# A change to a kernel

A Trainium2 kernel in Tile for eight cores. Each change is traced through the code before it is run; then its result is given, and at the end why.

## The inputs

From the reference program:

~~~python
D_MODEL = 1024
BATCH = 1
SEQ = 2048
DEPTH = 2
CTX_LEN = 256
GRID_W = 64
MIX = D_MODEL
BRANCH_W = MIX // 4
Q_BLOCK = 128
ROPE_THETA = 10000.0
EPS = 1e-6
DA_HEADS = 4
DA_QK = BRANCH_W // (2 * DA_HEADS)
DA_V = BRANCH_W // DA_HEADS
GQ_HEADS = 4
GQ_KV_HEADS = 2
GQ_HD = BRANCH_W // GQ_HEADS
SG_GROUPS = 4
SG_CHUNK = 128
GLA_HEADS = 4
GLA_DV = BRANCH_W // GLA_HEADS
GLA_DK = GLA_DV // 2
GLA_RANK = 16
GLA_NORMALIZER = 16.0
GLA_CHUNK = 32
IN_SIZES = (
    DA_HEADS * 2 * DA_QK, DA_HEADS * 2 * DA_QK, DA_HEADS * DA_V, BRANCH_W,
    GQ_HEADS * GQ_HD, GQ_KV_HEADS * GQ_HD, GQ_KV_HEADS * GQ_HD, BRANCH_W,
    BRANCH_W, BRANCH_W, BRANCH_W,
    GLA_HEADS * GLA_DK, GLA_HEADS * GLA_DK, GLA_HEADS * GLA_DV, BRANCH_W,
    GLA_RANK, GLA_RANK,
)
P_IN = sum(IN_SIZES)
kernel_name = "hybrid_parallel_heads_flow_backbone"
~~~

The reference program's inputs, by name, type and shape, before any split over the cores:

~~~text
x: bfloat16 [1, 2048, 1024]
c: bfloat16 [1, 1024]
ctx: bfloat16 [1, 256, 1024]
c_ctx: bfloat16 [1024]
ada_w: bfloat16 [2, 1024, 3072]
ada_b: bfloat16 [2, 3072]
norm_g: bfloat16 [2, 1024]
w_in: bfloat16 [2, 1024, 3360]
da_lq1: bfloat16 [2, 32]
da_lk1: bfloat16 [2, 32]
da_lq2: bfloat16 [2, 32]
da_lk2: bfloat16 [2, 32]
da_subln_g: bfloat16 [2, 64]
gq_qnorm_g: bfloat16 [2, 64]
gq_knorm_g: bfloat16 [2, 64]
sg_ln_g: bfloat16 [2, 256]
sg_ln_b: bfloat16 [2, 256]
sg_w: bfloat16 [2, 4, 128, 128]
sg_b: bfloat16 [2, 4, 128]
gla_w2_f: bfloat16 [2, 16, 128]
gla_b_f: bfloat16 [2, 128]
gla_w2_b: bfloat16 [2, 16, 128]
gla_b_b: bfloat16 [2, 128]
gla_norm_g: bfloat16 [2, 64]
w_out: bfloat16 [2, 1024, 1024]
final_norm_g: bfloat16 [1024]
~~~

## The kernel

This version passes the check below. Parts that the changes do not touch are left out, as marked.

~~~python
import math
import ml_dtypes
import numpy as np
import concourse.bass as bass
from concourse import mybir
F32 = mybir.dt.float32
F16 = mybir.dt.float16
BF = mybir.dt.bfloat16
ACTF = mybir.ActivationFunctionType
ALU = mybir.AluOpType
AX = mybir.AxisListType
GROUPS = [list(range(8))]
EPS = 1e-6
WAY8 = ("core_a", "core_b", "hbm")
def input_shard_spec():
    return {
        "x": (None, WAY8, None),
        "ctx": (None, WAY8, None),
        "ada_w": (None, None, WAY8),
        "ada_b": (None, WAY8),
    }
def _tables():
    def angles(dim):
        h = dim // 2
        inv = (10000.0 ** (-np.arange(0, h, 2, dtype=np.float32) / np.float32(h))).astype(np.float32)
        tok = np.arange(2048)
        rows = (tok // 64).astype(np.float32)
        cols = (tok % 64).astype(np.float32)
        ang = np.zeros((dim, 2048), np.float32)
        nf = h // 2
        for d in range(dim):
            pos = rows if d < h else cols
            ang[d] = pos * inv[(d % h) % nf]
        return ang
    def rot(dim):
        h = dim // 2
        nf = h // 2
        r = np.zeros((128, 128), np.float32)
        for b in range(128 // dim):
            for half in range(2):
                for i in range(nf):
                    a = b * dim + half * h + i
                    c = a + nf
                    r[c, a] = -1.0
                    r[a, c] = 1.0
        return r
    trig = np.zeros((8, 128, 4, 288), np.float32)
    for k, dim in enumerate((32, 64)):
        ang = np.tile(angles(dim), (128 // dim, 1))
# ... lines 50 to 90 left out
OFF = dict(aq=0, ak=256, av=512, az=768, bq=1024, bk=1280, bv=1408, bz=1536, cu=1792, cv=2048,
           cz=2304, dq=2560, dk=2688, dv=2816, dz=3072, dr=3328)
WGROUPS = dict(k3=((256, 512), (1280, 1408)), v3=((512, 768), (1408, 1536)), cv=((2048, 2304),),
               aq=((0, 256),), bq=((1024, 1280),), dqk=((2560, 2816),), dzr=((3072, 3360),), dv=((2816, 3072),),
               z1=((768, 1024), (1536, 1664)), z2=((1664, 1792), (2304, 2560)), cu=((1792, 2048),))
WTAG = dict(z1="k3", z2="v3", cu="cv")
def kernel(tc, ins, outs):
    nc = tc.nc
    V, S, G, T = nc.vector, nc.scalar, nc.gpsimd, nc.tensor
    out = outs[0]
    trig_np, seg_np, m16_np, gmask_np, bd_np, scan_np = _tables()
    trig_d = nc.inline_tensor(trig_np, name="trigtab")
    seg_d = nc.inline_tensor(seg_np, name="segtab")
    m16_d = nc.inline_tensor(m16_np, name="m16tab")
    gm_d = nc.inline_tensor(gmask_np, name="gmasktab")
    bd_d = nc.inline_tensor(bd_np, name="bdtab")
    scan_d = nc.inline_tensor(scan_np, name="scantab")
    S.preload_act_table_set("natural_log_exp_and_others")
    pid = nc.sync.partition_id()
    from contextlib import ExitStack
    ET = mybir.EngineType
    with ExitStack() as es:
        cp = es.enter_context(tc.sbuf_pool(name="const", bufs=1))
        wk = es.enter_context(tc.sbuf_pool(name="work", bufs=2))
        pb = es.enter_context(tc.psum_pool(name="pb", bufs=3))
        pw = es.enter_context(tc.psum_pool(name="pw", bufs=1))
        pv = es.enter_context(tc.psum_pool(name="pv", bufs=1))
        es.enter_context(tc.manual_schedule(engines={ET.PE, ET.Activation, ET.DVE, ET.Pool, ET.SP}))
        def wt(shape, dt=F32):
            return pw.tile(shape, dt, name="wt", tag="w")
        def ot(shape, dt=F32):
            return pv.tile(shape, dt, name="ot", tag="o")
        def bt():
            return pb.tile([128, 2, 512], F32, name="bt", tag="b")
        m16 = cp.tile([128, 9, 128], F16, name="m16")
        ident = m16[:, 0, :]
        NR = 72
        Kg = cp.tile([128, 8, 6, 288], F16, name="Kg")
        vec = cp.tile([128, 128], BF, name="vec")
        V.memset(vec[:], 0.0)
        xtok = wk.tile([128, 2, 1024], BF, name="xtok", tag="gl", bufs=1)
        ctok = wk.tile([32, 1024], BF, name="ctok", tag="SS", bufs=1)
        adaw = cp.tile([128, 2, 8, 384], BF, name="adaw", tag="Vg")
        nc.sync.dma_start(out=m16[:, 0, :], in_=m16_d[0])
        nc.sync.dma_start(out=vec[0:8, :], in_=ins["c"][0].rearrange("(a b) -> a b", b=128))
        nc.sync.dma_start(out=vec[8:16, :], in_=ins["c_ctx"].rearrange("(a b) -> a b", b=128))
        nc.sync.dma_start(out=vec[40:46, :], in_=ins["ada_b"].rearrange("l (a b) -> (l a) b", b=128))
        nc.sync.dma_start(out=vec[16:32, :], in_=ins["norm_g"].rearrange("l (a b) -> (l a) b", b=128))
        nc.sync.dma_start(out=vec[32:40, :], in_=ins["final_norm_g"].rearrange("(a b) -> a b", b=128))
        nc.sync.dma_start(out=xtok[:], in_=ins["x"][0].rearrange("(t p) d -> p t d", p=128))
        nc.sync.dma_start(out=adaw[:, 0], in_=ins["ada_w"][0].rearrange("(k p) c -> p k c", p=128))
        nc.sync.dma_start(out=ctok[:], in_=ins["ctx"][0])
        nc.sync.dma_start(out=adaw[:, 1], in_=ins["ada_w"][1].rearrange("(k p) c -> p k c", p=128))
        identb = cp.tile([128, 128], BF, name="identb")
        V.tensor_copy(identb[:], ident)
        wtiles = {}
        def load_w(l, names, gate=False):
            src = ins["w_in"][l].rearrange("(k p) c -> p k c", p=128)
            for nm in names:
                parts = WGROUPS[nm]
                n = sum(b - a for a, b in parts)
                t = cp.tile([128, 8, n], BF, name="w_" + nm, tag="w_" + WTAG.get(nm, nm))
                if gate:
                    G.memset(t[0:1, 0, 0:1], 0.0)
                o = 0
                for a, b in parts:
                    nc.sync.dma_start(out=t[:, :, o:o + b - a], in_=src[:, :, a:b])
                    for c in range(a, b, 32):
                        wtiles[(l, c)] = (t, o + c - a)
                    o += b - a
        def wcol(l, c0, n):
            t, o = wtiles[(l, c0)]
            return lambda k: t[:, k, o:o + n]
        trig = cp.tile([128, 4, 288], F32, name="trig")
        segm = cp.tile([128, 2, 8], F32, name="segm")
        gmask = cp.tile([128, 2, 128], F16, name="gmask")
        scanm = cp.tile([128, 592], BF, name="scanm")
        w2 = cp.tile([32, 2, 2, 128], BF, name="w2")
        V.memset(w2[:], 0.0)
        lamv = wk.tile([128, 4, 64], BF, name="lamv", tag="oa", bufs=1)
        lnv = cp.tile([128, 2, 2, 256], BF, name="lnv")
        sgb = cp.tile([1, 2, 4, 128], BF, name="sgb")
        sgbc = cp.tile([1, 4, 32], BF, name="sgbc")
        sgw = wk.tile([128, 2, 4, 128], BF, name="sgw", tag="dall", bufs=1)
        sgwc = cp.tile([32, 4, 128], BF, name="sgwc")
        onesb = cp.tile([128, 128], BF, name="onesb")
        V.memset(onesb[:], 1.0)
        epst = cp.tile([128, 1], F32, name="epst")
        V.memset(epst[:], EPS)
        onesf = cp.tile([128, 16], F32, name="onesf")
        V.memset(onesf[:], 1.0)
        bdb = cp.tile([128, 128], BF, name="bdb")
# ... lines 183 to 185 left out
        def late_loads():
            load_w(0, ("cv",), gate=True)
            for i, nm in enumerate(("sg_ln_g", "sg_ln_b")):
                nc.sync.dma_start(out=lnv[:, :, i, :], in_=ins[nm][:].unsqueeze(0).broadcast_to([128, 2, 256]))
            for i, nm in enumerate(("da_lq1", "da_lk1", "da_lq2", "da_lk2")):
                nc.sync.dma_start(out=lamv[:, i, :],
                                  in_=ins[nm].rearrange("l d -> (l d)").unsqueeze(0).broadcast_to([128, 64]))
            nc.sync.dma_start(out=sgw[:], in_=ins["sg_w"].rearrange("l g i j -> i l g j"))
            nc.sync.dma_start(out=sgb[:], in_=ins["sg_b"][:].unsqueeze(0))
            own = (pid % 4) * 32
            nc.sync.dma_start(out=sgwc[:], in_=ins["sg_w"][0][:, bass.ds(own, 32), :].rearrange("g i j -> i g j"))
            nc.sync.dma_start(out=sgbc[:], in_=ins["sg_b"][0:1, :, bass.ds(own, 32)])
            nc.sync.dma_start(out=gmask[:], in_=gm_d[:])
            nc.sync.dma_start(out=segm[:], in_=seg_d[bass.ds(pid, 1)].rearrange("a p b f -> (a p) b f"))
        kgf = Kg[:].rearrange("p r u f -> p (r u f)").bitcast(F32)
        one2 = float(np.array([1.0, 1.0], np.float16).view(np.float32)[0])
        G.memset(kgf[:, 3456:6912], one2)
        vecT = cp.tile([128, NR], F32, name="vecT")
        def vec_part(r0, r1, d0):
            vps = ot([128, NR], BF)
            T.transpose(vps[:, 0:r1 - r0], vec[r0:r1, :], identb[r0:r1, r0:r1])
            V.tensor_copy(vecT[:, d0:d0 + r1 - r0], vps[:, 0:r1 - r0])
        vec_part(0, 48, 0)
        sce = cp.tile([128, 16], F32, name="sce")
        S.activation(sce[:], vecT[:, 0:16], ACTF.Abs)
        S.activation(sce[:], sce[:], ACTF.Exp, scale=-1.0)
        S.activation(sce[:], sce[:], ACTF.Ln, bias=1.0)
        V.scalar_tensor_tensor(out=sce[:], in0=vecT[:, 0:16], scalar=0.0, in1=sce[:], op0=ALU.min, op1=ALU.subtract)
        S.activation(sce[:], sce[:], ACTF.Exp)
        sc16 = cp.tile([128, 8, 2], F16, name="sc16")
        V.tensor_tensor(out=sc16[:].rearrange("p k v -> p v k"), in0=vecT[:, 0:16].rearrange("p (v k) -> p v k", v=2),
                        in1=sce[:].rearrange("p (v k) -> p v k", v=2), op=ALU.mult)
        xT = cp.tile([128, 8, 288], F32, name="xT")
        sq = wk.tile([128, 8, 288], BF, name="sq", tag="sz", bufs=1)
        def sq_step(c, n):
            S.activation(sq[:, c, 0:n], xT[:, c, 0:n], ACTF.Square)
        def ones_step(ps, c, n):
            T.matmul(ps[:, 0:n], lhsT=onesb[:], rhs=sq[:, c, 0:n], start=(c == 0), stop=(c == 7))
        def rstd_fin(ps, n):
            r = wk.tile([128, 288], F32, name="rstd", tag="grs", bufs=1)
            S.activation(r[:, 0:n], ps[:, 0:n], ACTF.Ln, scale=1.0 / 1024, bias=epst[:])
            S.activation(r[:, 0:n], r[:, 0:n], ACTF.Exp, scale=-0.5)
            return r
        msend = cp.tile([128, 2, 6], F32, name="msend")
        def mod_part(l):
            mps = wt([128, 3, 2])
            for j in range(3):
                for k in range(8):
                    T.matmul(mps[:, j, :], lhsT=adaw[:, l, k, j * 128:(j + 1) * 128], rhs=sc16[:, k, :],
                             start=(k == 0), stop=(k == 7))
            V.tensor_tensor(out=msend[:, l].rearrange("p (a v) -> p a v", v=2), in0=mps[:],
                            in1=vecT[:, 40 + 3 * l:43 + 3 * l].unsqueeze(2).broadcast_to([128, 3, 2]), op=ALU.add)
        mall = cp.tile([128, 2, 8, 6], F32, name="mall")
        modv = cp.tile([128, 2, 24, 2], F32, name="modv")
        amul = cp.tile([128, 2, 8, 2], F32, name="amul")
        def mod_fin(l):
            V.tensor_copy(modv[:, l].rearrange("p (r j) v -> p r (j v)", r=8), mall[:, l])
            for v in range(2):
                V.scalar_tensor_tensor(out=amul[:, l, :, v], in0=modv[:, l, 8:16, v], scalar=1.0,
                                       in1=vecT[:, 16 + 8 * l:24 + 8 * l], op0=ALU.add, op1=ALU.mult)
        def warm(n):
            b = bt()
            for i in range(n):
                T.matmul(b[:, i % 2, :], lhsT=m16[:, 0, :], rhs=Kg[:, 0, 0:2, 0:256], start=True, stop=True)
        mod_block = ExitStack()
        mod_part(0)
        cc = mod_block.enter_context(tc.collective(replica_groups=GROUPS, shared_outs=[mall[:, 0]], sems=1))
        cc.remote_dma_broadcast_einops(mall[:, 0], msend[:, 0], remote_sem=cc.sems[0], repeat="R p f -> S p R f")
        load_w(0, ("k3",), gate=True)
        nc.sync.dma_start(out=m16[:, 1:9, :], in_=m16_d[1:9].rearrange("a p f -> p a f"))
        nc.sync.dma_start(out=trig[:], in_=trig_d[bass.ds(pid, 1)].rearrange("a p b f -> (a p) b f"))
        load_w(0, ("v3",))
        for i, nm in enumerate(("da_subln_g", "gq_qnorm_g", "gq_knorm_g", "gla_norm_g")):
            nc.sync.dma_start(out=vec[64 + 2 * i:66 + 2 * i, :].rearrange("l (h d) -> l h d", h=2),
                              in_=ins[nm][:].unsqueeze(1).broadcast_to([2, 2, 64]))
        nc.sync.dma_start(out=vec[72:74, :], in_=ins["gla_b_f"][:])
        nc.sync.dma_start(out=vec[74:76, :], in_=ins["gla_b_b"][:])
        load_w(0, ("bq", "aq", "dzr", "dqk"))
        nc.sync.dma_start(out=scanm[:], in_=scan_d[:])
        for d, nm in enumerate(("gla_w2_f", "gla_w2_b")):
            nc.sync.dma_start(out=w2[16 * d:16 * d + 16, :, d, :], in_=ins[nm].rearrange("l a b -> a l b"))
        load_w(0, ("dv",))
        V.memset(kgf[:, 0:3456], one2)
        pss = ot([128, 288])
        for c2 in range(4):
            b = bt()
            for i in range(2):
                c = 2 * c2 + i
                bb = b[:, i, 0:144].bitcast(BF)
                for t in range(2):
                    T.transpose(bb[:, t * 128:(t + 1) * 128], xtok[:, t, c * 128:(c + 1) * 128], identb[:])
                T.transpose(bb[:, 256:288], ctok[:, c * 128:(c + 1) * 128], identb[0:32, 0:32])
            V.tensor_copy(xT[:, 2 * c2:2 * c2 + 2, :], b[:, :, 0:144].bitcast(BF))
            for i in range(2):
                sq_step(2 * c2 + i, 288)
        mod_part(1)
        for c in range(8):
            ones_step(pss, c, 288)
        rs = rstd_fin(pss, 288)
        warm(9)
        kps = cp.tile([128, 6, 288], F16, name="kps")
        vsend = cp.tile([128, 2, 6, 65], F16, name="vsend")
        G.memset(vsend[:, :, :, 64:65], 1.0)
        vcs = cp.tile([32, 390], F16, name="vcs")
        vns = cp.tile([32, 256], F16, name="vns")
        G.memset(vcs[:].rearrange("p (u e) -> p u e", e=65)[:, :, 64:65], 1.0)
        Kc = cp.tile([128, 6, 256], F16, name="Kc")
        Vg = cp.tile([128, 8, 2, 390], F16, name="Vg", tag="Vg")
        Vc = cp.tile([128, 2, 390], F16, name="Vc")
        qda = cp.tile([128, 4, 288], F16, name="qda")
        qgq = cp.tile([128, 2, 2, 288], F16, name="qgq")
        mt = [cp.tile([128, 3, 128], F16, name=f"mt{u}") for u in range(4)]
        mt = [mt[0], mt[1], mt[0], mt[1], mt[2], mt[3]]
        vcd = [nc.dram_tensor(f"vcd{l}", [8, 32, 390], F16) for l in range(2)]
        vnd = nc.dram_tensor("vnd", [8, 32, 256], F16)
        sbd = cp.tile([128, 2, 8, 4, 64], F16, name="sbd")
        sinbd = cp.tile([128, 2, 2, 4, 64], F16, name="sinbd")
        qeb = cp.tile([128, 2, 4, 288], BF, name="qeb")
        neglam = cp.tile([128, 2], F32, name="neglam")
        sgwT = cp.tile([128, 2, 4, 128], F16, name="sgwT")
        sgwcT = cp.tile([128, 4, 32], F16, name="sgwcT")
        subg = cp.tile([128, 2], F32, name="subg")
        def late_compute(take, free):
            lamt = wk.tile([128, 2, 2, 32], F32, name="lamt", tag="t1")
# ... lines 310 to 312 left out
            lams = cp.tile([128, 2, 2], F32, name="lams")
            V.tensor_reduce(out=lams[:], in_=lamt[:], axis=AX.X, op=ALU.add)
            yield
            S.activation(lams[:], lams[:], ACTF.Exp)
            yield
            for l in range(2):
                li = 0.8 - 0.6 * math.exp(-0.3 * l)
                V.scalar_tensor_tensor(out=neglam[:, l:l + 1], in0=lams[:, 1, l:l + 1], scalar=-li,
                                       in1=lams[:, 0, l:l + 1], op0=ALU.add, op1=ALU.subtract)
                V.tensor_scalar(out=subg[:, l:l + 1], in0=vecT[:, 48 + l:49 + l], scalar1=1.0 - li, scalar2=None,
                                op0=ALU.mult)
                yield from take()
                ps = wt([128, 4, 128], BF)
                for g in range(4):
                    T.transpose(ps[:, g, :], sgw[:, l, g, :], identb[:])
                yield
                V.tensor_copy(sgwT[:, l], ps[:])
                free()
            yield from take()
            ps = wt([128, 4, 32], BF)
            for g in range(4):
                T.transpose(ps[:, g, :], sgwc[:, g, :], identb[0:32, 0:32])
            yield
            V.tensor_copy(sgwcT[:], ps[:])
            free()
            yield
        cc.wait_inc(cc.sems[0], 16, acquire=[mall[:, 0]])
        mod_block.close()
        mod_fin(0)
        for l in range(2):
            ctxq = l == 0
            NQ = 288 if ctxq else 256
            TT = 3 if ctxq else 2
            def proj(ps_ap, c0, n1):
                wf = wcol(l, c0, 128)
                for k in range(8):
                    T.matmul(ps_ap, lhsT=wf(k), rhs=hT[:, k, 0:n1], start=(k == 0), stop=(k == 7))
            def proj_tok(ps_ap, t, c0, n):
                wf = wcol(l, c0, n)
                t0, tn = (t * 128, 128) if t < 2 else (256, 32)
                for k in range(8):
                    T.matmul(ps_ap, lhsT=hT[:, k, t0:t0 + tn], rhs=wf(k), start=(k == 0), stop=(k == 7))
            hT = wk.tile([128, 8, 288], F16, name="hT", tag="hT", bufs=1)
            cmp_ = wk.tile([128, 8, 32], F32, name="cmp", tag="oa", bufs=1)
# ... lines 357 to 360 left out
            for c in range(8):
                tmp = wk.tile([128, 288], F32, name="htmp", tag="t1")
# ... lines 363 to 365 left out
            def trig_mul(eng, src, k, n):
                xc = wk.tile([128, 2, 288], F16, name="xcs", bufs=2)
                eng.tensor_tensor(out=xc[:, 0, 0:n], in0=src, in1=trig[:, 2 * k, 0:n], op=ALU.mult)
                eng.tensor_tensor(out=xc[:, 1, 0:n], in0=src, in1=trig[:, 2 * k + 1, 0:n], op=ALU.mult)
                return xc
            def perm_mm(b, xc, base, n):
                for i in range(2):
                    for w in range(2):
                        T.matmul(b[:, i, 0:n], lhsT=m16[:, base + 2 * w + i, :], rhs=xc[:, w, 0:n],
                                 start=(w == 0), stop=(w == 1))
            def gq_rms(ps, n):
                gs = wk.tile([128, 288], BF, name="gsq")
                S.activation(gs[:, 0:n], ps[:, 0:n], ACTF.Square)
                return gs
            def gq_scale(ps, gs, n, gcol):
                ss = ot([128, 288])
                T.matmul(ss[:, 0:n], lhsT=bdb[:], rhs=gs[:, 0:n], start=True, stop=True)
                r = wk.tile([128, 288], F32, name="grs", tag="grs", bufs=1)
                S.activation(r[:, 0:n], ss[:, 0:n], ACTF.Ln, scale=1.0 / 64, bias=epst[:])
                S.activation(r[:, 0:n], r[:, 0:n], ACTF.Exp, scale=-0.5)
                xr = wk.tile([128, 288], F32, name="xr", tag="t1")
                V.scalar_tensor_tensor(out=xr[:, 0:n], in0=ps[:, 0:n], scalar=vecT[:, gcol:gcol + 1], in1=r[:, 0:n],
                                       op0=ALU.mult, op1=ALU.mult)
                return xr
# ... lines 390 to 400 left out
            A = bt()
# ... lines 402 to 405 left out
            B = bt()
# ... lines 407 to 424 left out
            vn = wk.tile([128, 3, 256], F16, name="vn", bufs=1)
            def sgu_norm(ps, t):
                tn = 128 if t < 2 else 32
                st = wk.tile([128, 6], F32, name="bnst", bufs=3)
                mv = wk.tile([128, 2], F32, name="bnmv", bufs=3)
# ... lines 430 to 432 left out
                rr = wk.tile([128, 1], F32, name="lnr", bufs=3)
# ... lines 434 to 436 left out
                vt = wk.tile([128, 256], F32, name="lnt", tag="t1")
# ... lines 438 to 443 left out
            END = object()
            def together(gens):
                gens = list(gens)
                while gens:
                    gens = [g for g in gens if next(g, END) is not END]
                    yield
            def vn_loads():
                if ctxq:
                    vnc = box["vnc"] = wk.tile([128, 256], F16, name="vnc", bufs=1)
                    nc.sync.dma_start(out=vnc[:], in_=vnd[bass.ds((pid // 4) * 4, 4)].rearrange("r t f -> (r t) f"))
            wo = []
            def wo_loads():
                for hf in range(4):
                    wtl = cp.tile([128, 2, 1024], BF, name="wo", tag="w_" + ("dqk", "dv", "aq", "bq")[hf])
                    nc.sync.dma_start(out=wtl[:],
                                      in_=ins["w_out"][l].rearrange("(k p) c -> p k c", p=128)[:, 2 * hf:2 * hf + 2, :])
                    wo.append(wtl[:, 0, :])
                    wo.append(wtl[:, 1, :])
                if l == 0:
                    load_w(1, ("k3", "v3", "cv"))
            sz = wk.tile([128, 8, 288], F16, name="sz", tag="sz", bufs=1)
            ytok = wk.tile([128, 3, 8, 64], F16, name="ytok", bufs=1)
            dall = wk.tile([128, 3, 4, 64], F16, name="dall", tag="dall", bufs=1)
            lock = [True]
            def take():
                while lock[0]:
                    yield
                lock[0] = True
            def free():
                lock[0] = False
            def head_rms(src, p, n, dst):
                sq_ = wk.tile([128, 4, 64], F32, name="hsq", bufs=1)
                ss = wk.tile([128, 4], F32, name="hss", bufs=4)
                G.tensor_tensor(out=sq_[0:p, 0:n], in0=src, in1=src, op=ALU.mult)
                yield
                V.tensor_reduce(out=ss[0:p, 0:n], in_=sq_[0:p, 0:n], axis=AX.X, op=ALU.add)
                yield
                S.activation(ss[0:p, 0:n], ss[0:p, 0:n], ACTF.Ln, scale=1.0 / 64, bias=epst[0:p])
                S.activation(ss[0:p, 0:n], ss[0:p, 0:n], ACTF.Exp, scale=-0.5)
                yield
                G.tensor_tensor(out=dst, in0=src, in1=ss[0:p, 0:n].unsqueeze(2).broadcast_to([p, n, 64]), op=ALU.mult)
            def to_yT(src, c, gsc):
                while "yT" not in box:
                    yield
# ... lines 488 to 501 left out
            def fill_gla1():
                qT = wk.tile([128, 288], F32, name="qT", bufs=1)
                kT = wk.tile([128, 288], F32, name="kT", tag="kT", bufs=1)
                r16 = wk.tile([32, 288], F16, name="r16", tag="gsq")
                R = bt()
# ... lines 507 to 510 left out
                A = bt()
# ... lines 512 to 515 left out
                gx = wk.tile([128, 2, 2, 288], F32, name="gx", tag="gx", bufs=1)
                gt_ = gx[:, 0]
                ga = wk.tile([128, 2, 288], F32, name="ga", bufs=1)
                W = bt()
# ... lines 520 to 528 left out
                vtok = wk.tile([128, 3, 256], F16, name="vtok", bufs=1)
                B = bt()
# ... lines 531 to 533 left out
                B = bt()
# ... lines 535 to 538 left out
                P = gx[:, 1].rearrange("p d (c i) -> p d c i", i=32)
# ... lines 540 to 542 left out
                CL = wk.tile([128, 2, 9], F32, name="CL", bufs=1)
# ... lines 544 to 548 left out
                D = wk.tile([128, 18, 32], F32, name="gD", tag="ga", bufs=1)
# ... lines 550 to 552 left out
                kl = wk.tile([128, 2, 288], F16, name="kl", bufs=1)
                kb = kT[:].unsqueeze(1).broadcast_to([128, 2, 288])
                qb = qT[:].unsqueeze(1).broadcast_to([128, 2, 288])
                E = wk.tile([128, 2, 288], F32, name="gE", tag="gE", bufs=2)
                S.activation(E[:], D[:].rearrange("p (d c) i -> p d (c i)", d=2), ACTF.Exp, scale=1.0 / 16)
                DC = wk.tile([128, 2, 9], F32, name="DC", bufs=1)
                S.activation(DC[:], CL[:], ACTF.Exp, scale=1.0 / 16)
                I8 = wk.tile([128, 2, 8], F32, name="I8", bufs=1)
                CL8 = wk.tile([128, 2, 8], F32, name="CL8", bufs=1)
# ... lines 562 to 564 left out
                PF = wk.tile([128, 2, 8], F32, name="PF", bufs=1)
# ... lines 566 to 570 left out
                klt = wk.tile([128, 2, 3, 128], F16, name="klt", bufs=1)
# ... lines 572 to 580 left out
                UA, UB, UC = bt(), wt([128, 512]), ot([128, 512])
                def uslot(n, d):
                    s_ = (d * 3 + (n // 4)) * 64
                    return (UA[:, 0], UA[:, 1], UB, UC)[n % 4][:, s_:s_ + 64]
# ... lines 585 to 591 left out
                gls = wk.tile([128, 2, 2, 65], F32, name="gls", bufs=1)
                SS = wk.tile([128, 2, 8, 64], F32, name="SS", tag="SS", bufs=1)
# ... lines 594 to 614 left out
            def fill_sgv():
                C = bt()
# ... lines 617 to 628 left out
            def fill_state():
# ... lines 630 to 632 left out
                glall = wk.tile([128, 8, 260], F32, name="glall", tag="gl", bufs=1)
                with tc.collective(replica_groups=GROUPS, shared_outs=[glall[:]], sems=1) as cc:
# ... lines 635 to 637 left out
                    qe = wk.tile([128, 2, 288], BF, name="qe", bufs=1)
                    ke = wk.tile([128, 2, 288], BF, name="ke", bufs=1)
                    qe2 = wk.tile([128, 2, 256], F16, name="qe2", bufs=1)
                    Pd = P.rearrange("p d c i -> p d (c i)")
                    C2 = wk.tile([128, 2, 8, 32], F32, name="gC2", tag="ga", bufs=1)
# ... lines 643 to 645 left out
                    E1 = wk.tile([128, 2, 288], F32, name="gE", tag="gE", bufs=2)
                    S.activation(E1[:], Pd, ACTF.Exp, scale=-1.0 / 16)
                    E2 = wk.tile([128, 2, 288], F32, name="gE", tag="gE", bufs=2)
# ... lines 649 to 662 left out
                        G.tensor_copy(sbd[hs, 0, 1:8, h, :], box["SS"][hs, 0, 1:8, :])
                        S.copy(sbd[hs, 1, 0:7, h, :], box["SS"][hs, 1, 0:7, :])
                        yield
                    yield
                    cc.wait_inc(cc.sems[0], 16, acquire=[glall[:]])
                box["coll"] = True
                box.update(qe=qe, ke=ke, qe2=qe2, glall=glall)
                yield from fill_gla()
            def fill_z():
                for c, (a, b) in enumerate(((768, 896), (1536, 1664), (2304, 2432), (3072, 3200))):
                    Z = bt()
                    proj(Z[:, 0, 0:NQ], a, NQ)
                    proj(Z[:, 1, 0:NQ], b, NQ)
                    S.copy(sz[:, 2 * c:2 * c + 2, 0:NQ], Z[:, :, 0:NQ])
                    yield
                yield
                S.activation(sz[:, :, 0:NQ], sz[:, :, 0:NQ], ACTF.Silu)
                S.preload_act_table_set("natural_log_exp_and_others")
                yield
            def fill_late():
# ... lines 683 to 689 left out
                if ctxq:
                    with tc.collective(replica_groups=GROUPS, shared_outs=[vnd[:]], sems=1) as cc:
# ... lines 692 to 694 left out
                        for _ in range(4):
                            yield
                        cc.wait_inc(cc.sems[0], 16, acquire=[vnd[:]])
                    vn_loads()
                else:
# ... lines 700 to 704 left out
            def fill_sgu():
                U = bt()
# ... lines 707 to 712 left out
                yT = box["yT"] = wk.tile([128, 8, 288], F16, name="yT", tag="hT", bufs=1)
# ... lines 714 to 732 left out
            def fill_gla():
                vtok, qe, ke, qe2, glall = (box[n] for n in ("vtok", "qe", "ke", "qe2", "glall"))
                gl5 = glall[:].rearrange("p r (d s v) -> p d s r v", d=2, s=2)
                def combine(d, seg_ctx_only, dst):
                    segs = [0] if seg_ctx_only else ([0, 1] if d == 0 else [1, 0])
                    n = 8 * len(segs)
                    Lm = wk.tile([128, 16], F32, name="cLm", bufs=4)
# ... lines 740 to 744 left out
                    Pp = wk.tile([128, 16], F32, name="cPp", bufs=4)
                    V.tensor_tensor_scan(out=Pp[:, 0:n], data0=onesf[:, 0:n], data1=Lm[:, 0:n], initial=0.0,
                                         op0=ALU.mult, op1=ALU.add)
                    co = wk.tile([128, 16], F32, name="cco", bufs=4)
# ... lines 749 to 756 left out
                    pr = wk.tile([128, 16, 64], F32, name="cpr", tag="SS", bufs=1)
# ... lines 758 to 766 left out
                    si = wk.tile([128, 64], F32, name="csi")
# ... lines 768 to 771 left out
                am = wk.tile([128, 2, 2, 4, 128], F16, name="am", tag="gx", bufs=1)
                amc = wk.tile([32, 2, 4, 32], F16, name="amc", bufs=1)
                combs = [combine(d, e, int(e)) for d in range(2) for e in ((False, True) if ctxq else (False,))]
                def states():
                    while "vn" not in box or "coll" not in box:
                        yield
                    yield
                    for cb in combs:
                        yield from cb
                    box["st"] = True
# ... lines 782 to 797 left out
                gtok = wk.tile([128, 3, 4, 64], F16, name="gtok", tag="kT", bufs=1)
                for t in range(TT):
# ... lines 800 to 826 left out
                    of = wk.tile([128, 4, 64], F32, name="of", bufs=1)
# ... lines 828 to 836 left out
            def fill_q():
# ... lines 838 to 845 left out
                rq = wk.tile([128, 2, 288], F32, name="rq", tag="gE")
                S.activation(rq[:, :, 0:NQ], ssb[:, :, 0:NQ], ACTF.Ln, scale=1.0 / 64, bias=epst[:])
                S.activation(rq[:, :, 0:NQ], rq[:, :, 0:NQ], ACTF.Exp, scale=-0.5)
                A = bt()
# ... lines 850 to 852 left out
                for g in range(2):
                    xr = wk.tile([128, 288], F32, name="xr", tag="t1")
# ... lines 855 to 871 left out
            with tc.collective(replica_groups=GROUPS,
# ... lines 873 to 875 left out
                for i, r0 in enumerate((0, 64)):
                    cc.remote_dma_broadcast_einops(Kg[r0:r0 + 32, :, 0:4, :].rearrange("p r u f -> p r (u f)"),
                                                   kps[r0:r0 + 32, 0:4, :].rearrange("p u f -> p (u f)"),
                                                   remote_sem=cc.sems[1 + i], repeat=bc)
                cc.remote_dma_broadcast_einops(Vg[:].rearrange("p r t f -> p r (t f)"),
                                               vsend[:].rearrange("p t u f -> p (t u f)"), remote_sem=cc.sems[3], repeat=bc)
                cc.remote_dma_broadcast_einops(vcd[l][:], vcs[:], remote_sem=cc.sems[4], repeat="R p f -> S R p f")
                if l == 0:
                    cc.remote_dma_broadcast_einops(mall[:, 1], msend[:, 1], remote_sem=cc.sems[5], repeat=bc)
                load_w(l, ("z1", "z2"), gate=True)
                if l == 0:
                    late_loads()
# ... lines 888 to 890 left out
                while gq in live:
                    live = [g for g in live if next(g, END) is not END]
                cc.wait_inc(cc.sems[0], 16, acquire=[Kg[0:64, :, 4:6, :]])
                for i, r0 in enumerate((0, 64)):
                    cc.wait_inc(cc.sems[1 + i], 16, acquire=[Kg[r0:r0 + 32, :, 0:4, :]])
                cc.wait_inc(cc.sems[3], 16, acquire=[Vg[:]])
                cc.wait_inc(cc.sems[4], 16, acquire=[vcd[l][:]])
                if l == 0:
                    cc.wait_inc(cc.sems[5], 16, acquire=[mall[:, 1]])
            nc.sync.dma_start(out=Vc[:], in_=vcd[l][:].rearrange("(c r) t f -> (r t) c f", c=2))
            G.tensor_copy(Kc[:].rearrange("p u (r f) -> p u r f", r=8), Kg[:, :, :, 256:288].rearrange("p r u f -> p u r f"))
            def qsrc(u, m, a, b):
                if u < 4:
                    return qda[64 * m:64 * m + 64, u, a:b]
                return qgq[:, u - 4, m, a:b]
            def krows(u, m):
                return slice(64 * m, 64 * m + 64) if u < 4 else slice(0, 128)
            def p1(u):
                pm = wk.tile([128, 3, 2, 5], F32, name="pm")
                for t in range(2):
                    for kb_ in range(4):
                        b = bt()
                        for m in range(2):
                            T.matmul(b[:, m, :], lhsT=qsrc(u, m, t * 128, t * 128 + 128),
                                     rhs=Kg[krows(u, m), 2 * kb_:2 * kb_ + 2, u, 0:256], start=True, stop=True)
                        V.tensor_reduce(out=pm[:, t, :, kb_], in_=b[:], axis=AX.X, op=ALU.max)
                        yield
                b = bt()
                for t in range(2):
                    for m in range(2):
                        T.matmul(b[:, m, t * 256:t * 256 + 256], lhsT=qsrc(u, m, t * 128, t * 128 + 128),
                                 rhs=Kc[krows(u, m), u, :], start=True, stop=True, skip_group_check=True)
                V.tensor_reduce(out=pm[:, 0:2, :, 4].rearrange("p t m -> p m t"),
                                in_=b[:].rearrange("p m (t k) -> p m t k", t=2), axis=AX.X, op=ALU.max)
                if ctxq:
                    b = bt()
                    for m in range(2):
                        T.matmul(b[0:32, m, 0:256], lhsT=qsrc(u, m, 256, 288), rhs=Kc[krows(u, m), u, :],
# ... lines 929 to 934 left out
                if ctxq:
                    V.tensor_scalar(out=mt[u][0:32, 2, rows[0]:rows[1] + 1:st], in0=pm[0:32, 2, :, 4], scalar1=-1.0,
                                    scalar2=None, op0=ALU.mult)
                yield
                b = bt()
                ps = b[:, 0, 0:144].bitcast(F16)
                for t in range(2):
# ... lines 942 to 945 left out
                for m in range(2):
                    r = rows[m]
                    d = qda[r:r + 1, u, 0:NQ] if u < 4 else qgq[r:r + 1, u - 4, m, 0:NQ]
                    if m:
                        S.copy(d, ps[r:r + 1, 0:NQ])
                    else:
                        V.tensor_copy(d, ps[r:r + 1, 0:NQ])
                yield
            def scores(u, i):
                b = bt()
                pt = wk.tile([128, 2, 512], F16, name="pt", bufs=3)
                if i < 8:
                    for j in range(2):
                        if u < 4:
                            for m in range(2):
                                T.matmul(b[:, m, j * 256:(j + 1) * 256], lhsT=Kg[krows(u, m), i, u, j * 128:(j + 1) * 128],
                                         rhs=qsrc(u, m, 0, 256), start=True, stop=True, skip_group_check=True)
                        else:
                            T.matmul(b[:, j, :], lhsT=Kg[:, i, u, j * 128:(j + 1) * 128],
                                     rhs=qgq[:, u - 4, :, 0:256], start=True, stop=True)
                    S.activation(pt[:], b[:], ACTF.Exp)
                else:
                    c = i - 8
                    for m in range(2):
                        T.matmul(b[:, m, 0:NQ], lhsT=Kc[krows(u, m), u, 128 * c:128 * c + 128], rhs=qsrc(u, m, 0, NQ),
                                 start=True, stop=True)
                    S.activation(pt[:, :, 0:NQ], b[:, :, 0:NQ], ACTF.Exp)
                return pt
            def values(u, i, pt, o):
                def pvmm(slot, tn, lhsT, rhs):
                    T.matmul(o[0:tn, slot, :], lhsT=lhsT, rhs=rhs, start=(i == 0 and slot == 0 and lhsT is first[0]),
                             stop=(i == 9), skip_group_check=True)
                first = [None]
                if i < 8:
                    for j in range(2):
                        for t in range(2):
                            for m in range(2):
                                if u < 4:
                                    w = pt[:, m, j * 256 + t * 128:j * 256 + t * 128 + 128]
                                else:
                                    w = pt[:, j, m * 256 + t * 128:m * 256 + t * 128 + 128]
                                if first[0] is None:
                                    first[0] = w
                                pvmm(t * 2 + m, 128, w, Vg[:, i, j, u * 65:u * 65 + 65])
                else:
# ... lines 991 to 995 left out
            def normalise(u, o):
                rl = wk.tile([128, 6], F32, name="rl")
                for (p, s0, s1) in ((128, 0, 4), (32, 4, 6))[0:TT - 1]:
# ... lines 999 to 1006 left out
                    else:
                        rv = rl[0:p, s0:s1].rearrange("p (t m) -> p t m", m=2)
                        V.tensor_scalar(out=rv[:, :, 1], in0=rv[:, :, 1], scalar1=neglam[0:p, l:l + 1], scalar2=None,
                                        op0=ALU.mult)
                        a_ = wk.tile([128, 6, 64], F32, name="oa", tag="oa", bufs=1)
                        V.tensor_tensor(out=a_[0:p, s0:s1], in0=o[0:p, s0:s1, 0:64], in1=rb, op=ALU.mult)
                        av = a_[0:p, s0:s1].rearrange("p (t m) e -> p t m e", m=2)
                        G.tensor_tensor(out=dall[0:p, t0:t1, u, :], in0=av[:, :, 0, :], in1=av[:, :, 1, :], op=ALU.add)
                threads.append(post(u))
            def post(u):
                for _ in range(3):
                    yield
                if u >= 4:
                    yield from to_yT(lambda p, t: ytok[0:p, t, 2 * (u - 2):2 * (u - 2) + 2, :].rearrange("p h v -> p (h v)"),
                                     u - 2, None)
                elif u % 2:
                    gens = []
                    for t in range(TT):
                        p = 128 if t < 2 else 32
                        gens.append(head_rms(dall[0:p, t, u - 1:u + 1], p, 2, ytok[0:p, t, u - 1:u + 1]))
                    yield from together(gens)
                    yield
                    yield
                    yield from to_yT(lambda p, t: ytok[0:p, t, u - 1:u + 1, :].rearrange("p h v -> p (h v)"), u // 2,
                                     subg[:, l:l + 1])
            threads = []
            def tick(n=2):
                k = 0
                for g in list(threads):
                    if k == n:
                        break
                    if next(g, END) is END:
                        threads.remove(g)
                    k += 1
            order = (4, 5, 0, 1, 2, 3)
            done1 = []
            def p1_all():
                for u in order:
                    yield from p1(u)
                    done1.append(u)
            g1 = p1_all()
            threads += [gg] if gg in live else []
            threads += [fill_z(), fill_late()]
            stream = [(u, i) for u in order for i in range(10)]
            pend, nrm, o = [], None, None
            pos, slot = 0, 0
            while pos < len(stream) or pend or nrm:
                if pos < len(stream):
                    u, i = stream[pos]
                    if i or (u in done1 and "free" in box):
                        pend.append((u, i, scores(u, i)))
                        pos += 1
                    else:
                        pend.append(None)
                else:
                    pend.append(None)
                if nrm:
                    normalise(*nrm)
                    nrm = None
                next(g1, None)
                if pos == 0:
                    next(g1, None)
                if len(pend) > 2:
                    e = pend.pop(0)
                    if e:
                        u, i, pt = e
                        if i == 0:
                            o = ot([128, 6, 65])
                        values(u, i, pt, o)
                        if i == 9:
                            nrm = (u, o)
                if pos == len(stream) and not any(pend):
                    pend = []
                tick(3 if slot > 3 else 1)
                slot += 1
            while threads:
                tick(4)
            yT = box["yT"]
            sq = wk.tile([128, 8, 288], BF, name="sq", tag="sz", bufs=1)
            pss = ot([128, 288])
            for n2 in range(4):
                b = bt()
                for i in range(2):
                    n = 2 * n2 + i
                    for j, c in enumerate((4, 5, 6, 7, 2, 3, 0, 1)):
                        T.matmul(b[:, i, 0:NQ], lhsT=wo[c][:, n * 128:(n + 1) * 128], rhs=yT[:, c, 0:NQ],
                                 start=(j == 0), stop=(j == 7))
                    for v, (a, e) in enumerate(((0, 256), (256, 288))[0:2 if ctxq else 1]):
                        V.scalar_tensor_tensor(out=xT[:, n, a:e], in0=b[:, i, a:e], scalar=modv[:, l, 16 + n, v:v + 1],
                                               in1=xT[:, n, a:e], op0=ALU.mult, op1=ALU.add)
                    sq_step(n, NQ)
                if n2 > 1:
                    ones_step(pss, 2 * n2 - 4, NQ)
                    ones_step(pss, 2 * n2 - 3, NQ)
            for n in range(4, 8):
                ones_step(pss, n, NQ)
            if l == 0:
                warm(8)
            rs = rstd_fin(pss, NQ)
            if l == 0:
                load_w(1, ("bq", "aq", "dqk", "dzr", "dv"))
        xf = wk.tile([128, 8, 256], BF, name="xf", tag="sz", bufs=1)
        for c in range(8):
            V.scalar_tensor_tensor(out=xf[:, c, :], in0=xT[:, c, 0:256], scalar=vecT[:, 32 + c:33 + c], in1=rs[:, 0:256],
                                   op0=ALU.mult, op1=ALU.mult)
        osend = wk.tile([128, 2, 1024], BF, name="osend", tag="gl", bufs=1)
        for t in range(2):
            b = bt()
            ps = b[:, 0, :].bitcast(BF)
            for c in range(8):
                T.transpose(ps[:, c * 128:(c + 1) * 128], xf[:, c, t * 128:(t + 1) * 128], identb[:])
            S.copy(osend[:, t, :], ps[:])
        tags = ("dqk", "dv", "aq", "bq", "cv", "k3", "v3", "dzr")
        ogs = [cp.tile([128, 8, 256], BF, name=f"og{i}", tag="w_" + tags[i]) for i in range(8)]
        outv = out[0].rearrange("(r t p) d -> p r t d", r=8, t=2)
        with tc.collective(replica_groups=GROUPS, shared_outs=[og[:] for og in ogs], sems=8) as cc:
            for i in range(8):
                cc.remote_dma_broadcast_einops(ogs[i][:], osend[:, i // 4, 256 * (i % 4):256 * (i % 4) + 256],
                                               remote_sem=cc.sems[i], repeat="R p f -> S p R f")
            for i in range(8):
                cc.wait_inc(cc.sems[i], 16, acquire=[ogs[i][:]])
        for i in range(8):
            nc.sync.dma_start(out=outv[:, :, i // 4, 256 * (i % 4):256 * (i % 4) + 256], in_=ogs[i][:])
~~~

## The check

Each version is built for the chip and then run in the instruction-level simulator with its race detector on. The run must end, and the outputs must be finite and agree with the reference within bounds. A version can fail by a data race, a semaphore race, a deadlock, NaN or inf, wrong values, a read of memory that it has not written, or a refusal by the build. The simulator fills memory that was never written with NaN and refuses most reads of bytes that still belong to an earlier tile. Tile gives a tile its slot at its first write; tiles of one tag take their slots in the order in which the code first writes them, while other ready work may be reordered; a deadlock over slots is found when the kernel is built.

## Change 1, to the kernel above

~~~diff
--- before.py
+++ after.py
@@ -3,6 +3,7 @@
 import numpy as np
 import concourse.bass as bass
 from concourse import mybir
+from concourse.replica_groups import CoreAddress, get_dma_mask_from_physical, logical_to_physical_core_id
 F32 = mybir.dt.float32
 F16 = mybir.dt.float16
 BF = mybir.dt.bfloat16
@@ -125,7 +126,7 @@
         m16 = cp.tile([128, 9, 128], F16, name="m16")
         ident = m16[:, 0, :]
         NR = 72
-        Kg = cp.tile([128, 8, 6, 288], F16, name="Kg")
+        Kg = cp.tile([128, 8, 6, 288], F16, name="Kg", tag="Kg")
         vec = cp.tile([128, 128], BF, name="vec")
         V.memset(vec[:], 0.0)
         xtok = wk.tile([128, 2, 1024], BF, name="xtok", tag="gl", bufs=1)
@@ -1082,6 +1083,8 @@
             while threads:
                 tick(4)
             yT = box["yT"]
+            if l == 1:
+                break
             sq = wk.tile([128, 8, 288], BF, name="sq", tag="sz", bufs=1)
             pss = ot([128, 288])
             for n2 in range(4):
@@ -1100,30 +1103,71 @@
                     ones_step(pss, 2 * n2 - 3, NQ)
             for n in range(4, 8):
                 ones_step(pss, n, NQ)
-            if l == 0:
-                warm(8)
+            warm(8)
             rs = rstd_fin(pss, NQ)
-            if l == 0:
-                load_w(1, ("bq", "aq", "dqk", "dzr", "dv"))
-        xf = wk.tile([128, 8, 256], BF, name="xf", tag="sz", bufs=1)
-        for c in range(8):
-            V.scalar_tensor_tensor(out=xf[:, c, :], in0=xT[:, c, 0:256], scalar=vecT[:, 32 + c:33 + c], in1=rs[:, 0:256],
-                                   op0=ALU.mult, op1=ALU.mult)
+            load_w(1, ("bq", "aq", "dqk", "dzr", "dv"))
+        ogK = cp.tile([128, 6, 2, 1024], BF, name="ogK", tag="Kg")
+        ogx = [cp.tile([128, 2, 1024], BF, name=f"og{nm}", tag="w_" + nm) for nm in ("cv", "dzr")]
+        ogs = [ogK[:, i] for i in range(6)] + [t[:] for t in ogx]
         osend = wk.tile([128, 2, 1024], BF, name="osend", tag="gl", bufs=1)
-        for t in range(2):
-            b = bt()
-            ps = b[:, 0, :].bitcast(BF)
-            for c in range(8):
-                T.transpose(ps[:, c * 128:(c + 1) * 128], xf[:, c, t * 128:(t + 1) * 128], identb[:])
-            S.copy(osend[:, t, :], ps[:])
-        tags = ("dqk", "dv", "aq", "bq", "cv", "k3", "v3", "dzr")
-        ogs = [cp.tile([128, 8, 256], BF, name=f"og{i}", tag="w_" + tags[i]) for i in range(8)]
+        with tc.collective(replica_groups=GROUPS, shared_outs=[ogK[:], ogx[0][:], ogx[1][:]], sems=8) as cc:
+            sq = wk.tile([128, 8, 288], BF, name="sq", tag="sz", bufs=1)
+            xg = wk.tile([128, 8, 256], BF, name="xg", tag="SS", bufs=1)
+            pst = ot([128, 2])
+            bo = bt()
+            bo = bo[:].rearrange("p t f -> p (t f)").bitcast(BF).rearrange("p (t f) -> p t f", t=2)
+            def tail_step(n):
+                for t in range(2):
+                    T.matmul(pst[:, t:t + 1], lhsT=sq[:, n, t * 128:t * 128 + 128], rhs=onesb[:, 0:1],
+                             start=(n == 0 and t == 0), stop=(n == 7), skip_group_check=True)
+                    T.transpose(bo[:, t, n * 128:(n + 1) * 128], xg[:, n, t * 128:t * 128 + 128], identb[:])
+            for n2 in range(4):
+                b = bt()
+                for i in range(2):
+                    n = 2 * n2 + i
+                    for j, c in enumerate((4, 5, 6, 7, 2, 3, 0, 1)):
+                        T.matmul(b[:, i, 0:256], lhsT=wo[c][:, n * 128:(n + 1) * 128], rhs=yT[:, c, 0:256],
+                                 start=(j == 0), stop=(j == 7))
+                    V.scalar_tensor_tensor(out=xT[:, n, 0:256], in0=b[:, i, 0:256], scalar=modv[:, 1, 16 + n, 0:1],
+                                           in1=xT[:, n, 0:256], op0=ALU.mult, op1=ALU.add)
+                    sq_step(n, 256)
+                    V.tensor_scalar(out=xg[:, n, :], in0=xT[:, n, 0:256], scalar1=vecT[:, 32 + n:33 + n], scalar2=None,
+                                    op0=ALU.mult)
+                    if n > 1:
+                        tail_step(n - 2)
+            tail_step(6)
+            tail_step(7)
+            r2 = wk.tile([128, 2], F32, name="r2", bufs=1)
+            S.activation(r2[:], pst[:], ACTF.Ln, scale=1.0 / 1024, bias=epst[:])
+            S.activation(r2[:], r2[:], ACTF.Exp, scale=-0.5)
+            S.activation(osend[:, 0, :], bo[:, 0, :], ACTF.Copy, scale=r2[:, 0:1])
+            V.tensor_scalar(out=osend[:, 1, :], in0=bo[:, 1, :], scalar1=r2[:, 1:2], scalar2=None, op0=ALU.mult)
+            for arm in tc.SwitchCoreId([ET.Pool]):
+                rank = arm.logical % 8
+                first = logical_to_physical_core_id(arm.logical - rank, arm.node_id_4)
+                if rank:
+                    mask = get_dma_mask_from_physical(arm.pa.phys, first)
+                    to = CoreAddress.from_physical(first)
+                    for t in range(2):
+                        i = 4 * t + rank // 2
+                        cc.remote_dma(ogs[i][:, rank % 2, :], osend[:, t, :], remote_sem=cc.sems[i], pid=to.pnc,
+                                      routing_id=to.rid, dma_engine_mask=mask)
+                else:
+                    cc.wait_entry_barrier(synchronizes=[ogK[:], ogx[0][:], ogx[1][:]])
+                    for t in range(2):
+                        for j in range(4):
+                            inc = 0
+                            for r in (2 * j, 2 * j + 1):
+                                if r:
+                                    src = logical_to_physical_core_id(arm.logical + r, arm.node_id_4)
+                                    inc += bin(get_dma_mask_from_physical(src, first)).count("1")
+                            cc.wait_inc(cc.sems[4 * t + j], inc, acquire=[ogs[4 * t + j]])
         outv = out[0].rearrange("(r t p) d -> p r t d", r=8, t=2)
-        with tc.collective(replica_groups=GROUPS, shared_outs=[og[:] for og in ogs], sems=8) as cc:
+        with tc.If(pid == 0):
             for i in range(8):
-                cc.remote_dma_broadcast_einops(ogs[i][:], osend[:, i // 4, 256 * (i % 4):256 * (i % 4) + 256],
-                                               remote_sem=cc.sems[i], repeat="R p f -> S p R f")
-            for i in range(8):
-                cc.wait_inc(cc.sems[i], 16, acquire=[ogs[i][:]])
-        for i in range(8):
-            nc.sync.dma_start(out=outv[:, :, i // 4, 256 * (i % 4):256 * (i % 4) + 256], in_=ogs[i][:])
+                j = i % 4
+                if j:
+                    nc.sync.dma_start(out=outv[:, 2 * j:2 * j + 2, i // 4, :], in_=ogs[i])
+                else:
+                    nc.sync.dma_start(out=outv[:, 0, i // 4, :], in_=osend[:, i // 4, :])
+                    nc.sync.dma_start(out=outv[:, 1, i // 4, :], in_=ogs[i][:, 1, :])
~~~

### Trace

1. Diff, in order.
 - Import of `CoreAddress`, `get_dma_mask_from_physical`, `logical_to_physical_core_id`.
 - `Kg` gets an explicit tag `"Kg"` in the bufs=1 `const` pool.
 - `break` at `l == 1` after `yT`, so layer 1 leaves before the old output projection; `warm(8)` and `load_w(1, ...)` become unconditional.
 - `xf`, its transposes and eight `og` tiles go. New: `ogK` on tag `Kg`, `ogx` on `w_cv` and `w_dzr`, the list `ogs` of eight views.
 - One collective with 8 semaphores now encloses a new tail: `sq` (tag `sz`), `xg` (tag `SS`), `pst` (tag `o`), `bo` (tag `b`), `r2`.
 - A Pool `SwitchCoreId` replaces the broadcast: ranks 1-7 send to rank 0, which waits.
 - Output DMAs stand under `tc.If(pid == 0)`.

2. Control flow. With l=0 the `break` is skipped, the projection runs, `warm(8)`, `rstd_fin` and `load_w` run exactly as their `if l == 0` forms did. With l=1 the `break` leaves `l` at 1, `wo` holding layer 1's eight views and `yT` set. The removed l=1 work was `sq`, `pss`, projection and `rs`; the tail redoes the first three, and `rs` after layer 1 has no reader left. `modv[:, 1, 16 + n, 0:1]` is the old l=1, v=0 operand, and l=1 had only token range (0, 256). Values match.

3. Space. `Kg` is 8*6*288*2 = 27,648 B per partition; `ogK` is 6*2*1024*2 = 24,576 B, so the slot does not grow. `ogx` tiles are 4,096 B; `w_cv` is 8*256*2 = 4,096 and `w_dzr` 8*288*2 = 4,608. `xg` is 4,096 B, equal to `SS` (2*8*64*4). `osend` at 4,096 is below `glall` at 8,320. Only `r2`, 8 B before padding, is new. Growth is small.

4. PSUM space and slot order. A `bt` tile is two banks; three slots make six, plus one each for `w` and `o`: eight banks. Could `bo`, live through the tail, starve the rotation? First writes go: b for n2=0, b for n2=1, then `bo` at `tail_step(0)` (reached at n=2, after n=2's matmuls), then b for n2=2 and n2=3. The two other slots alternate: n2=2 takes n2=0's slot, whose last readers are the two `V.scalar_tensor_tensor` calls for n=0 and 1. Those need only earlier PE work. n2=3 similarly follows n=2 and 3. Five first writes, never more than three live: no cycle.

5. PE order against DVE and ACT. At n=2, `tail_step(0)` needs `sq[:, 0]` and `xg[:, 0]`. Both follow from `xT[:, 0]`, which follows n=0's matmuls. At n=7, `tail_step(5)`; after the loops 6 and 7. Every dependency points backwards in program order. `pst` takes the `o` slot after the last `normalise` reads it; the loop `while pos < len(stream) or pend or nrm` runs every normalise before the tail.

6. Accumulation in `pst`. Two columns share a bank and quadrants. Start is set only for n=0, t=0. The PSUM page of the Trainium skill says a first matmul clears the bits of the whole bank over the written quadrants; so column 1's n=0 matmul finds a clear bit and overwrites, and n=1..7 add on both columns. That is the skill's first idiom, disjoint columns with one clear. Output is [token, 1]: `lhsT` is [128 channels, 128 tokens] and the rhs is a column of ones. Correct sum of squares.

7. `bo` layout. [128, 2, 512] fp32 flattens to 1,024 fp32, 2,048 bf16, then [2, 1024]: each t is exactly one bank. Transposes of n=0..7 fill 8*128 = 1,024 columns. A bf16 transpose clears the bank's bits, yet nothing accumulates in those banks, and `pst` is in another. Pairs are aligned: 128 columns, unit step, 256-byte starts. Each element lands where named.

8. Evacuation. ACT reads `bo[:, 0]`, DVE reads `bo[:, 1]`: separate banks, so simultaneous reads do not collide. The scale is per token, and tokens are partitions here, so `r2[:, t:t+1]` is the right [128,1] operand. `Copy` with a pointer scale: the skill's ScalarE pages state scale may be a per-partition pointer and that copy sits in every table set. `r2` is written in full by Ln and Exp before either use. The bf16 rounding of x*g now precedes the rstd multiply, giving one extra bf16 rounding, relative error of order 2^-9, unlike a broken formula.

9. Is `sq` whole where read? `sq_step(n, 256)` writes 0:256 and `tail_step` reads at most 256. The closure sees the rebound `sq` of the kernel function. Covered.

10. Old contents of the receiving buffers. `Kg` is read by `warm`, `p1`, `scores` and the `Kc` copy, all issued before the tail; layer 1's own remote writes into it are acquired in full before use. `w_dzr` and `w_cv` are read by projections in threads that `while threads` drains; the exact `cu`/`cv` reads lie in left-out lines. A remote sender must not write before rank 0's old readers finish: the three buffers stand in `shared_outs`, the same entry handshake that guarded the eight `og` tiles. Rank 0 sends nothing and so calls `cc.wait_entry_barrier(synchronizes=...)` naming all three.

11. Semaphore sums. Sender rank 5, t=1: i = 4 + 2 = 6, half 1. Receiver t=1, j=2: ranks 4 and 5, `sems[6]`, `ogs[6]`. Rank 1, t=0: `sems[0]`, half 1; receiver j=0 skips r=0 and counts rank 1 only. Rank 7, t=1: `sems[7]`. Each wait asks the sum of popcounts of the masks formed by the same function with arguments (source, first), as the senders do. Only the total of both senders satisfies it, so no early completion passes. Whether the increment of `remote_dma` is one per mask bit is not printed; the two sides agree on that formula. Two sends of one rank use different semaphores.

12. Output. For j=1..3 `outv[:, 2j:2j+2, t, :]` is [128,2,1024] from `ogs[i]`; j=0 takes rank 0 from `osend` and rank 1 from half 1. Half 0 of `ogs[0]` and `ogs[4]` is never written and never read. All 16 (r, t) blocks are written. The SP DMA follows Pool's acquire on that view; both names are tracked tiles.

13. Is writing only on core 0 enough? Formerly every core wrote all of `out`. The printed text does not say which cores' outputs are compared; if all are, cores 1-7 would hold unwritten data. `pid == 0` agrees with `rank == 0` as the receiving core. This is the open point, and nothing printed shows the other cores' copies are needed.

14. Weighing. No certain fault turned up. The riskiest new access is the remote write into `ogK` over the former `Kg`; `shared_outs=[ogK[:], ogx[0][:], ogx[1][:]]` with the entry handshake closes it, and `cc.wait_inc(cc.sems[4 * t + j], inc, ...)` closes the read. What remains is the core-0-only output and the unseen remote DMA builder. The forecast is a pass.

Verdict before the run: it passes the check (chance of passing: 71 in 100).

### Result

The version passed the check.

## Why change 1 passed

A near version read memory that it had not written, or went out of bounds:

~~~text
concourse.bass_interp.WorkerFailure: Worker process crashed during simulation: 2 (exit code 1), 3 (exit code 1), 4 (exit code 1), 5 (exit code 1), 6 (exit code 1)
Worker 2 raised RuntimeError: Attempt to read data for sbuf tensor ogK_4516 (id: 447) accessed memory that's potentially conflicting with
- Kg_115 (line 129, id: 7)
(The other workers' errors are in this exception's `raised`, and on stderr.)
~~~

From that version to this one:

~~~diff
--- before.py
+++ after.py
@@ -1164,9 +1164,10 @@
                             cc.wait_inc(cc.sems[4 * t + j], inc, acquire=[ogs[4 * t + j]])
         outv = out[0].rearrange("(r t p) d -> p r t d", r=8, t=2)
-        for i in range(8):
-            j = i % 4
-            if j:
-                nc.sync.dma_start(out=outv[:, 2 * j:2 * j + 2, i // 4, :], in_=ogs[i])
-            else:
-                nc.sync.dma_start(out=outv[:, 0, i // 4, :], in_=osend[:, i // 4, :])
-                nc.sync.dma_start(out=outv[:, 1, i // 4, :], in_=ogs[i][:, 1, :])
+        with tc.If(pid == 0):
+            for i in range(8):
+                j = i % 4
+                if j:
+                    nc.sync.dma_start(out=outv[:, 2 * j:2 * j + 2, i // 4, :], in_=ogs[i])
+                else:
+                    nc.sync.dma_start(out=outv[:, 0, i // 4, :], in_=osend[:, i // 4, :])
+                    nc.sync.dma_start(out=outv[:, 1, i // 4, :], in_=ogs[i][:, 1, :])
~~~

The riskiest place is the output on cores that receive nothing. In the `SwitchCoreId` arms every nonzero rank executes `cc.remote_dma(...)`, whose target is `first`, the physical id of rank 0. So `ogs` is filled only on rank 0; elsewhere `ogK` is allocated on tag `Kg` but nothing writes it, and its bytes still belong to `Kg`. `with tc.If(pid == 0):` keeps every read of `ogs` on the one core that received data, and that core's reads follow the `wait_inc` counts.

The near version differs only in that `If`. Its loop ran `in_=ogs[i]` on all cores, and worker 2 was stopped with "Attempt to read data for sbuf tensor ogK_4516" conflicting with `Kg_115`; workers 3, 4, 5 and 6 also failed, likely by the same read. The rule, that most reads of bytes that still belong to an earlier tile are refused, comes from the check and its message. On rank 0 the announced counts hold back the reading DMAs themselves, since `cc.wait_inc` by default executes nothing; after the arms join, a dependent waits for the largest count announced.

The run shows that the check accepts `out` written by core 0 alone. That this would serve on a chip was not run.

The trace in hindsight. The deciding place is step 13, where the `If` is treated as a doubt about missing outputs; it is the protection. Step 13's "nothing printed shows the other cores' copies are needed" stays true, and the pass settles that doubt. Step 14 closes the read with `cc.wait_inc(...)` alone, which covers rank 0 only; ranks 1-7 have no writer for `ogs`, so only `tc.If(pid == 0)` closes theirs. Step 12's "The SP DMA follows Pool's acquire" is false: the wait executes nothing on Pool, and the DMA itself waits for the count. The byte sums, the bank layout and the semaphore indices recount correctly. Step 10 rests partly on left-out lines for the `cu`/`cv` reads; step 11 leaves the increment per mask bit as an assumption.

To carry over. When a broadcast to all cores becomes a gather to one, list for each core who writes the receive buffers, and check that every later read of them runs only where a sender or a local write filled them.
